# A change to a kernel

A Trainium2 kernel in raw Bass. Each change is traced through the code before it is run; then its result is given, and at the end why.

## The inputs

From the reference program:

~~~python
D_MODEL = 1024
BATCH = 1
SEQ = 1024
DEPTH = 1
CTX_LEN = 256
GRID_W = 64
ROPE_THETA = 10000.0
NORM_EPS = 1e-6
Q_BLOCK = 128
A_HEADS = 4
A_HEAD_DIM = 64
A_WIDTH = A_HEADS * 2 * A_HEAD_DIM
B_HEADS = 8
B_NOPE = 64
B_ROPE = 32
B_VDIM = 64
B_Q_RANK = 256
B_KV_RANK = 128
B_WIDTH = B_HEADS * B_VDIM
MIX_WIDTH = A_WIDTH + B_WIDTH
IN_WIDTH = 3 * A_WIDTH + B_Q_RANK + B_KV_RANK + B_ROPE
SPLIT_POINTS = (A_WIDTH, 2 * A_WIDTH, 3 * A_WIDTH, 3 * A_WIDTH + B_Q_RANK,
                3 * A_WIDTH + B_Q_RANK + B_KV_RANK)
FFN_HIDDEN = -(-8 * D_MODEL // (3 * 256)) * 256
HEAD_DIM = 128
DN_HEADS = D_MODEL // 256
DN_WIDTH = DN_HEADS * HEAD_DIM
CONV_WIDTH = 4
CHUNK = 64
SWA_GROUPS = ((128, 1), (512, 4), (2048, 16))
N_GROUPS = 3
SWA_HEADS = D_MODEL // 256
SWA_WIDTH = SWA_HEADS * HEAD_DIM
ROPE_DIM = HEAD_DIM // 4
ROPE_THETA_2 = 500000.0
N_BRANCHES = 2
EPS = 1e-6
NEG_INF = -1e30
IN_COLS = sum(IN_SIZES)
_drawn_inputs = setup_inputs
def setup_inputs(seed=0):
    out = dict(first_inputs(seed))
    for name, value in second_inputs(seed + 1).items():
        if name != "x":
            out[name + "_2"] = value
    return out
def setup_inputs(seed=0):
    import zlib
    import numpy as np
    out = dict(_drawn_inputs(seed))
    spreads = {}
    factors = {'b_ada': 4.157,
     'q_a_norm': 8.0,
     'kv_a_norm': 8.0,
     'w_q_up': 2.717,
     'diff_lambda': 4.982,
     'diff_subln': 5.815,
     'norm_w_2': 5.251,
     'dn_dt_bias_2': 8.0,
     'dn_norm_w_2': 8.0,
     'q_norm_w_2': 8.0,
     'k_norm_w_2': 8.0}
    for name, (base, spread) in spreads.items():
        noise = np.random.default_rng([zlib.crc32(name.encode()), seed]).standard_normal(out[name].shape)
        drawn = base * np.exp(spread * noise) if base else spread * noise
        out[name] = __import__('jax').numpy.asarray(drawn.astype(out[name].dtype))
    for name, factor in factors.items():
        out[name] = (out[name] * factor).astype(out[name].dtype)
    return out
~~~

## The kernel

This version passes the check below. Parts that the changes do not touch are left out, as marked.

~~~python
import math
from contextlib import ExitStack
import numpy as np
import concourse.bass as bass
from concourse import mybir
F32 = mybir.dt.float32
F32R = mybir.dt.float32r
ALU = mybir.AluOpType
ACT = mybir.ActivationFunctionType
AX_X = mybir.AxisListType.X
ds = bass.ds
P = 128
D = 1024
KT = D // P
LAT, CTX = 1024, 256
TOK = LAT + CTX
NQ = LAT // P
NKEY = TOK // P
BANK = 512
# ... lines 20 to 26 left out
SCALE_A = 64.0 ** -0.5
SCALE_B = 96.0 ** -0.5
SCALE_S = 128.0 ** -0.5
DN = 4
GROUPS = ((128, 1), (512, 4), (2048, 16))
PAD = 8
LEVELS = 7
# ... lines 34 to 38 left out
ROW_AT = {}
for _name, _n in ROWS:
    ROW_AT[_name] = sum(n for _, n in ROWS[:len(ROW_AT)])
# ... lines 42 to 64 left out
    for lv in range(1, LEVELS):
# ... lines 66 to 108 left out
def build(nc, t):
    ctx = ExitStack()
    sem = lambda name: ctx.enter_context(nc.semaphore(name))
# ... lines 112 to 120 left out
    level = [consts[:, 6 + n, :] for n in range(LEVELS)]
    pcol = at("pcol", 7808, 144)
# ... lines 123 to 158 left out
    pt = at("pt", A0 + 26112, TOK)
# ... lines 160 to 176 left out
    pt_b = at("pt_b", A0 + 27648, TOK)
# ... lines 178 to 203 left out
    qkv = at("qkv", A0, 12, LAT)
# ... lines 205 to 207 left out
    dn = at("dn", A0 + 40400, DN, LAT)
    heads = lambda name, n: at(name, A0 + n, DN, P)
    st_qkv = at("st_qkv", A0 + 12288, 12, P)
    eg, dc, db, u_t, a_t = (heads(n, 13824 + 512 * j) for j, n in enumerate(("eg", "dc", "db", "u_t", "a_t")))
    kbg, ktail, vbeta, qg = (heads(n, 16384 + 512 * j) for j, n in enumerate(("kbg", "ktail", "vbeta", "qg")))
    tt, tm, ym, u_s, w_t, v_new, state, o_n, gx, s_dec = (heads(n, 34816 + 512 * j) for j, n in enumerate(
# ... lines 214 to 223 left out
    g_c, e_gc, beta_eg, tail, o_ss = (at(n, A0 + 40328 + 8 * j, 4) for j, n in enumerate(("g_c", "e_gc", "beta_eg", "tail", "o_ss")))
# ... lines 225 to 250 left out
    ps = ctx.enter_context(nc.psum_tensor("ps", [P, 8 * BANK], F32))
    bank = lambda b, n=BANK: ps[:, b * BANK:b * BANK + n]
    x_scratch = nc.dram_tensor("x_scratch", [P, KT, LAT], F32, kind="Internal").ap()
    FREE = 1
# ... lines 255 to 288 left out
    dve_did, dve_link, dve_enter, dve_leave = chain(nc.vector, dve_step)
    act_did, act_link, act_enter, act_leave = chain(nc.scalar, act_step)
    norm_squared, norm_summed, norm_rooted, norm_scaled, norm_rounded, norm_finished = (
        sem(f"norm_{n}") for n in ("squared", "summed", "rooted", "scaled", "rounded", "finished"))
    norm_pieces = [0, 0]
    def norm(x, nk, pieces, u, rs, gain, shift, hi, lo, out=None):
        before, before_split = norm_pieces
# ... lines 296 to 299 left out
        def norm_act(act):
            for p, (o, n, which) in enumerate(pieces):
# ... lines 302 to 307 left out
                nc.scalar.activation(rs[:, 0:n], rs[:, 0:n], ACT.Exp, scale=-0.5).then_inc(norm_rooted, 1)
# ... lines 309 to 320 left out
        def norm_dve(dve):
            for p, (o, n, which) in enumerate(pieces):
# ... lines 323 to 337 left out
                nc.vector.tensor_tensor(view(lo, o, n), u[:, 0:nk, 0:n],
                                        view(hi, o, n).bitcast(F32), ALU.subtract).then_inc(norm_finished, 1)
        return norm_act, norm_pe, norm_dve, before
    eps_col = at("eps_col", 8600, 1)
# ... lines 342 to 354 left out
    def gemm(pe, m, s, hi, lo, pieces, first=None):
        pe.wait_ge(w_split[s], m + 1)
        for k in range(KT):
            for n_pass, (w, a) in enumerate(((w_hi, hi), (w_hi, lo), (w_lo, hi))):
# ... lines 359 to 362 left out
    two = lambda b: [(b, 0, 512), (b + 1, 512, 512)]
    three = lambda b: two(b) + [(b + 2, 1024, 256)]
    tmp_full, rope_done, rot_done = pair("tmp_full"), pair("rope_done"), pair("rot_done")
    v_full, v_turned, v_kept = pair("v_full"), pair("v_turned"), pair("v_kept")
    c_kept = sem("c_kept")
    q_staged, scores_ready, maxed, e_ready = sem("q_staged"), sem("scores_ready"), sem("maxed"), sem("e_ready")
    mixed, turned, pt_dve, pt_act = sem("mixed"), sem("turned"), sem("pt_dve"), sem("pt_act")
    o_kept = sem("o_kept")
    qb_staged, b_scores, b_maxed, b_e, b_turned = sem("qb_staged"), sem("b_scores"), sem("b_maxed"), sem("b_e"), sem("b_turned")
    b_pt0, b_pt1, b_pt2, b_av, b_kept = sem("b_pt0"), sem("b_pt1"), sem("b_pt2"), sem("b_av"), sem("b_kept")
    up_in, up_hi, up_split = sem("up_in"), sem("up_hi"), sem("up_split")
    kr_rot, vb_mm, vb_kept = sem("kr_rot"), sem("vb_mm"), sem("vb_kept")
    qb_mm, qb_tmp, qb_rot, qb_done, kb_mm, kb_kept = (sem(n) for n in ("qb_mm", "qb_tmp", "qb_rot", "qb_done", "kb_mm", "kb_kept"))
    cat_scaled, cat_turned, cat_taken, cat_rounded = sem("cat_scaled"), pair("cat_turned"), pair("cat_taken"), pair("cat_rounded")
# ... lines 377 to 386 left out
    w_out2_v = t["w_out_2"].rearrange("l (k p) n -> p (l k) n", p=P)
    x_rows, ctx_rows = t["x"].rearrange("b n d -> (b n) d"), t["ctx"].rearrange("b n d -> (b n) d")
    lam_summed, lam_exp, o_mm, att_ready = sem("lam_summed"), sem("lam_exp"), sem("o_mm"), sem("att_ready")
# ... lines 390 to 397 stand in the diff
    win_in, zs_in, pt_even, pt_odd = S("win_in", "zs_in", "pt_even", "pt_odd")
    split_hi = sem("split_hi")
    xp_in, y_stored = pair("xp_in"), pair("y_stored")
    A_TILES = A_HEADS * NQ
    y_mm, y_masked, z_mm, tt_new, t_new, uw_mm, uw_kept, ws_mm, v_new_ready = (
        scores_ready, maxed, e_ready, mixed, turned, pt_dve, pt_act, o_mm, o_kept)
    B_TILES = B_HEADS * NQ
    s_mm, s_masked, s_exp, so_mm, so_kept, so_scaled, so_turned, s_turned = (
        b_scores, b_maxed, b_e, b_av, b_kept, b_pt0, b_pt1, b_pt2)
    qk_in, qk_mm, qk_rooted, qk_done, vs_in, vs_turned, vs_done = (
        qb_mm, qb_rot, qb_tmp, qb_done, kb_mm, kb_kept, qb_staged)
    CAT_PAIRS = KT // 2
# ... lines 410 to 421 left out
    zeroed, w_rounded, wd_rounded = sem("zeroed"), pair("w_rounded"), pair("wd_rounded")
    block = ctx.enter_context(nc.Block())
    @block.sync
    def _(sp):
# ... lines 426 to 434 left out
        for name, n in ROWS:
# ... lines 436 to 438 left out
            sp.dma_start(param_rows[ROW_AT[name]:ROW_AT[name] + n, 0, :], src).then_inc(params_in, 16)
        sp.dma_start(param_rows[0:48, 1, :], t["conv_w_2"].rearrange("l j o (f n) -> (l j o f) n", n=P)).then_inc(params_in, 16)
        sp.dma_start(lam_in[:, :, :, :].rearrange("p a b n -> p (a b n)"),
                     t["diff_lambda"].rearrange("l a n -> l (a n)").broadcast_to([P, 256])).then_inc(small_in, 16)
        sp.dma_start(alog[:, :], t["dn_a_log_2"].broadcast_to([P, 4])).then_inc(small_in, 16)
        sp.dma_start(dtb[:, :], t["dn_dt_bias_2"].broadcast_to([P, 4])).then_inc(small_in, 16)
# ... lines 445 to 532 left out
        with sp.Fori(0, 4) as i:
            for s in range(2):
                chunk(i + M_OUT2, s, w_out2_v[:, :, ds(i * 256 + s * P, P)])
                sp.wait_ge(y_added[s], i + CAT_PAIRS + FREE)
                sp.dma_start(x_piece[:, s, :], x_scratch[:, ds(i * 2 + s, 1), :].rearrange("p k n -> p (k n)")).then_inc(xp_in[s], 16)
    @block.gpsimd
    def _(pool):
        for freed in (*rope_done, *v_kept, kv_turned, ops_ready, dn_kept, state_new, *y_stored, o_mm, b_kept, e_ready,
                      o_kept, b_e, *added):
            pool.sem_inc(freed, FREE)
        nc.gpsimd.memset(zero[:, :], 0.0).then_inc(zeroed, 1)
        pool.wait_ge(zeroed, 1)
        def split_chunk(m, s, raw, hi, lo, loaded, used, rounded, split):
            flat = lambda w: w[:, s, :, :].rearrange("p k n -> p (k n)")
# ... lines 547 to 570 left out
    def _(act):
        act.wait_ge(lam_summed, 1)
        nc.scalar.activation(lam_e[:, :], lam_e[:, :], ACT.Exp).then_inc(lam_exp, 1)
        act.wait_ge(params_turned, 2)
        nc.scalar.activation(pcol[:, 0:N_ROWS], bank(6, N_ROWS), ACT.Copy)
        nc.scalar.activation(pcol[:, CONV_AT:CONV_AT + 48], bank(7, 48), ACT.Copy).then_inc(pcol_ready, 1)
        act.wait_ge(pcol_ready, 1)
        nc.scalar.activation(silu_c[:, :, :].rearrange("p k w -> p w k"),
                             pcol[:, 48:64].rearrange("p (w k) -> p w k", w=2), ACT.Silu).then_inc(silu_ready, 1)
        with act.Fori(0, 5) as i:
            for s in range(2):
                act.wait_ge(x_turned[s], i + 1)
                nc.scalar.activation(xt5[:, 0:4, ds(i * 256 + s * P, P)],
                                     bank(2 * s).rearrange("p (k n) -> p k n", k=4), ACT.Copy).then_inc(xt_act[s], 1)
# ... lines 585 to 588 left out
        for m, keys, n0 in ((M_Q, False, 0), (M_K, True, 2)):
            with act.Fori(0, 2) as i:
                for s in range(2):
                    act.wait_ge(w_done[s], i + m + 1)
                    act.wait_ge(rope_done[s], i + n0 + FREE)
                    if keys:
                        nc.scalar.activation(k_a[:, ds(i * 2 + s, 1), LAT:TOK], bank(3 * s + 2, CTX).rearrange("p (k n) -> p k n", k=1), ACT.Copy)
                    nc.scalar.activation(rope_tmp[:, s, :], bank(3 * s, LAT), ACT.Copy).then_inc(tmp_full[s], 1)
        meet(act, "proj_q")
        with act.Fori(0, 2) as i:
            for s in range(2):
                act.wait_ge(w_done[s], i + M_V + 1)
                nc.scalar.activation(v_tmp[:, s, :], bank(3 * s, TOK), ACT.Copy).then_inc(v_full[s], 1)
        meet(act, "proj_v")
        for s in range(2):
            act.wait_ge(w_done[s], M_C + 1)
            nc.scalar.activation(cq[:, s, :], bank(3 * s, LAT), ACT.Copy).then_inc(c_kept, 1)
        for s, dst in enumerate((ckv[:, :], kr[0:BD, :])):
            act.wait_ge(w_done[s], M_C + 2)
            nc.scalar.activation(dst, ps[0:BD if s else P, 3 * s * BANK:3 * s * BANK + TOK], ACT.Copy)
        meet(act, "proj_c")
        def square_output(h, qt):
            act.wait_ge(o_kept, h * NQ + qt + 1 + FREE)
            nc.scalar.activation(sq_junk[:, qt % 2, :], att[:, qt, ds(h * P, P)], ACT.Square, accum_out=st_a[:, ds(h * NQ + qt, 1)])
# ... lines 613 to 619 stand in the diff
                act.wait_ge(maxed, h * NQ + qt + 1)
                for w in range(2):
                    last = nc.scalar.activation(e_a[:, qt % 2, w, :], ps[:, w * TOK:(w + 1) * TOK], ACT.Exp,
                                                bias=st_m[:, qt % 2, w:w + 1], scale=SCALE_A,
                                                accum_out=st_s[:, qt % 2, w:w + 1])
                last.then_inc(e_ready, 1)
                if qt >= 2:
                    square_output(h, qt - 2)
            take_transposes(NQ - 1)
# ... lines 629 to 637 left out
        nc.scalar.activation(kvup_hi[:, :], kvup_raw[:, :], ACT.Copy).then_inc(up_hi, 1)
        meet(act, "prep_b")
        for g in range(2):
            for h in range(4):
# ... lines 642 to 645 left out
                nc.scalar.activation(tmp_b[0:BD, h % 2, :], ps[0:BD, 0:LAT], ACT.Copy).then_inc(qb_tmp, 1)
                act.wait_ge(kb_mm, n + 1)
                nc.scalar.activation(k_b[0:NOPE, h, :], ps[0:NOPE, 4 * BANK:4 * BANK + TOK], ACT.Copy).then_inc(kb_kept, 1)
            meet(act, f"heads_b{g}")
            with act.Fori(0, 4) as h:
                act.wait_ge(b_kept, h * NQ + g * 32 + FREE)
# ... lines 652 to 659 stand in the diff
                    if qt:
                        take_transposes(qt - 1)
                    act.wait_ge(b_maxed, n + 1)
                    nc.scalar.activation(e_b[:, qt % 2, :], bank(b, TOK), ACT.Exp, bias=st_b[:, qt % 2, 0:1],
                                         scale=SCALE_B, accum_out=st_b[:, qt % 2, 1:2]).then_inc(b_e, 1)
                take_transposes(NQ - 1)
            meet(act, f"attn_b{g}")
        act_link(nc.scalar.activation(st_a[:, :], st_a[:, :], ACT.Ln, bias=eps_col[:, 0:1], scale=1.0 / P))
        nc.scalar.activation(st_a[:, :], st_a[:, :], ACT.Exp, scale=-0.5).then_inc(cat_scaled, 1)
        for f in range(KT):
            s = f % 2
            act.wait_ge(cat_taken[s], f // 2 + 1)
            nc.scalar.activation(cat_hi[:, f, :], cat_t[:, s, :], ACT.Copy).then_inc(cat_rounded[s], 1)
# ... lines 673 to 676 left out
        def gate_and_round(i):
# ... lines 678 to 681 left out
            for s in range(2):
                act.wait_ge(wd_done[1], i)
                act.wait_ge(up_mixed[s], i + 1)
                nc.scalar.activation(hid_hi[:, s, :], hid[:, s, :], ACT.Copy).then_inc(hid_rounded[s], 1)
# ... lines 686 to 694 left out
        with act.Fori(0, 6) as i:
            for s in range(2):
                act.wait_ge(w_done[s], i + M_DN + 1)
                act.wait_ge(conv_done[s], i + CAT_PAIRS)
                nc.scalar.activation(conv_in[:, s, PAD:PAD + LAT], bank(2 * s, LAT), ACT.Copy).then_inc(conv_full[s], 1)
# ... lines 700 to 709 left out
        nc.scalar.activation(w_ba_hi[:, :, :], w_ba[:, :, :], ACT.Copy).then_inc(ba_hi, 1)
        meet(act, "dn_proj")
        with act.Fori(0, 4) as i:
# ... lines 713 to 717 left out
            for s in range(2):
                act.wait_ge(d_summed[s], i + 1 + V_PAIRS)
                act_link(nc.scalar.activation(rs_d[:, s, :], bank(2 * s, LAT), ACT.Ln, bias=eps_col[:, 0:1], scale=float(P)))
                nc.scalar.activation(rs_d[:, s, :], rs_d[:, s, :], ACT.Exp, scale=-0.5).then_inc(d_rooted[s], 1)
            act_leave(2, 4)
        act.wait_ge(ba_kept, 1)
        nc.scalar.activation(beta[:, :, :], gb[:, :, 0:4], ACT.Exp, scale=-1.0)
        nc.scalar.activation(ealog[:, :], alog[:, :], ACT.Exp)
        act.wait_ge(g_abs, 1)
        nc.scalar.activation(g_e[:, :, :], g_e[:, :, :], ACT.Exp, scale=-1.0).then_inc(gb_exp, 1)
        act.wait_ge(g_one, 1)
# ... lines 729 to 756 stand in the diff
            def root(j):
                act.wait_ge(qk_mm, h * 6 + j + 1 + B_HEADS)
                act.wait_ge(qk_done, h * 6 + j + B_HEADS)
                act_link(nc.scalar.activation(rs_s[:, :], bank(4, LAT), ACT.Ln, bias=eps_col[:, 0:1]))
                nc.scalar.activation(rs_s[:, :], rs_s[:, :], ACT.Exp, scale=-0.5).then_inc(qk_rooted, 1)
            act.wait_ge(so_kept, h * NQ + B_TILES + FREE)
            for c in range(10):
                s = c % 2
                act.wait_ge(w_done[s], h * 5 + M_SWA + c // 2 + 1)
                if c < 6:
                    if c >= 2:
                        act.wait_ge(qk_done, h * 6 + c - 1 + B_HEADS)
                    norm_w = ROW_AT["q_norm_w_2"] + c
                    nc.scalar.activation(tmp_s[:, s, :], bank(2 * s, LAT), ACT.Copy, scale=pcol[:, norm_w:norm_w + 1])
                    nc.scalar.activation(sq_s[:, s, :], bank(2 * s, LAT), ACT.Square).then_inc(qk_in, 1)
                elif c < 9:
# ... lines 773 to 776 left out
                    nc.scalar.activation(tmp_s[:, s, :], bank(2 * s, LAT), ACT.Copy).then_inc(vs_in, 1)
# ... lines 778 to 782 left out
            for n in range(NQ):
# ... lines 784 to 786 left out
                nc.scalar.activation(s_m[:, s, 0:width], s_m[:, s, 0:width], ACT.Exp, bias=st_w[:, s, 4:5],
                                     accum_out=st_w[:, s, 5:6]).then_inc(s_exp, 1)
                for b in range(1, BATCHES[n], 2):
                    act.wait_ge(s_turned, h * ALL_BATCHES + sum(BATCHES[:n]) + b + 1 + B_TILES)
                    w = min(BANK, width - b * BANK)
                    nc.scalar.activation(pt_s[:, 1, 0:w], bank(5, w), ACT.Copy).then_inc(pt_odd, 1)
# ... lines 793 to 800 left out
        nc.scalar.activation(dn_hi[:, :, :], dn[:, :, :], ACT.Copy).then_inc(split_hi, 1)
        nc.scalar.activation(sw_hi[:, :, :], sw[:, :, :], ACT.Copy).then_inc(split_hi, 1)
# ... lines 803 to 810 left out
        with act.Fori(0, 4) as i:
            for s in range(2):
                act.wait_ge(y_turned[s], i + 1 + DOWNS)
                act.wait_ge(y_stored[s], i * 16 + FREE)
# ... lines 815 to 818 left out
        for s in range(2):
            act.wait_ge(y_stored[s], 64 + FREE)
    @block.vector
    def _(dve):
# ... lines 823 to 856 left out
        with dve.Fori(0, 2) as i:
            for s in range(2):
                dve.wait_ge(v_turned[s], i + 1)
                nc.vector.tensor_copy(v_a[:, :, ds(i * 256 + s * P, P)],
                                      bank(3 * s, TOK).rearrange("p (t n) -> p t n", n=P)).then_inc(v_kept[s], 1)
        meet(dve, "proj_v")
        dve.wait_ge(lam_exp, 1)
        nc.vector.scalar_tensor_tensor(minus_lam[:, :], lam_e[:, 1:2], -LAM_INIT, lam_e[:, 0:1], ALU.add, ALU.subtract)
# ... lines 865 to 867 left out
        with dve.Fori(0, A_HEADS) as h:
            dve_enter(h, 3 * NQ)
            dve.wait_ge(o_mm, h * NQ + FREE)
            for w in range(2):
# ... lines 872 to 881 stand in the diff
                                        None, ALU.mult).then_inc(o_kept, 1)
            for qt in range(NQ):
                s, n = qt % 2, h * NQ + qt
# ... lines 885 to 892 stand in the diff
                nc.vector.scalar_tensor_tensor(prob[:, s, :], e_a[:, s, 1, :], st_c[:, s, :], e_a[:, s, 0, :],
# ... lines 894 to 900 stand in the diff
        add_ada_bias(16, 48, ps[:, 7 * BANK + 384:7 * BANK + 448])
        dve.wait_ge(up_in, 64)
        norm_cq_dve(dve)
        norm_kv_dve(dve)
        dve.wait_ge(up_hi, 1)
        nc.vector.tensor_tensor(qup_lo[:, :, :], qup_raw[:, :, :], qup_hi[:, :, :].bitcast(F32), ALU.subtract)
        nc.vector.tensor_tensor(kvup_lo[:, :], kvup_raw[:, :], kvup_hi[:, :].bitcast(F32), ALU.subtract).then_inc(up_split, 1)
# ... lines 908 to 916 left out
        for g in range(2):
            for h in range(4):
# ... lines 919 to 922 left out
                dve.wait_ge(qb_rot, n + 1)
                dve_link(nc.vector.tensor_tensor(tmp_b[0:BD, h % 2, :], ps[0:BD, 2 * BANK:4 * BANK], sin_b[0:BD, :], ALU.mult))
                nc.vector.tensor_tensor(q_b[0:BD, h, :], q_b[0:BD, h, :], tmp_b[0:BD, h % 2, :], ALU.add).then_inc(qb_done, 1)
# ... lines 926 to 939 stand in the diff
                    nc.vector.tensor_scalar(att[:, qt, ds(h * 64 + 512 + g * 256, 64)], ps[:, t0:t0 + 64], st_b[:, s, 3:4], None, ALU.mult)\
                        .then_inc(b_kept, 1)
                for qt in range(NQ):
                    s, n = qt % 2, h * NQ + g * 32 + qt
                    dve.wait_ge(b_scores, n + 1)
# ... lines 945 to 953 stand in the diff
        dve.wait_ge(cat_scaled, 1)
        for qt in range(NQ):
            a = att[:, qt, 0:512].rearrange("p (h n) -> p h n", h=A_HEADS)
            last = nc.vector.tensor_tensor(a, a, st_a[:, :].rearrange("p (h q w) -> p h q w", q=NQ, w=1)[:, :, qt, :]
                                           .broadcast_to([P, A_HEADS, P]), ALU.mult)
# ... lines 959 to 1026 left out
        nc.vector.tensor_tensor(w_ba_lo[:, :, :], w_ba[:, :, :], w_ba_hi[:, :, :].bitcast(F32), ALU.subtract).then_inc(ba_split, 1)
# ... lines 1028 to 1030 left out
        for f0, scale in ((0, SCALE_S), (2, 1.0)):
            with dve.Fori(0, 2) as i:
                for s in range(2):
                    dve.wait_ge(d_rooted[s], i + f0 + 1 + V_PAIRS + FREE)
                    x = qkv[:, ds(i * 2 + 2 * f0 + s, 1), :].rearrange("p k n -> p (k n)")
                    nc.vector.scalar_tensor_tensor(x, x, scale, rs_d[:, s, :], ALU.mult, ALU.mult).then_inc(d_scaled[s], 1)
        per_head = lambda a: a[:, :].rearrange("p (c n) -> p c n", c=1).broadcast_to([P, 8, 4])
# ... lines 1038 to 1046 left out
        nc.vector.scalar_tensor_tensor(g_log[:, :, :], g_x[:, :, :], -1.0, per_head(ealog), ALU.mult, ALU.mult)
        nc.vector.memset(state[:, :, :], 0.0)
        meet(dve, "dn_l2")
        flat = lambda a: a[:, :, :].rearrange("p h n -> p (h n)")
        over_heads = lambda m: m.rearrange("p (h n) -> p h n", h=1).broadcast_to([P, DN, P])
# ... lines 1052 to 1059 stand in the diff
            dve.wait_ge(gc_mm, c + 1)
            dve_link(nc.vector.tensor_copy(g_c[:, :], bank(2, 4)))
# ... lines 1062 to 1067 stand in the diff
            dve_link(tt_(flat(db), bank(1), flat(dc), ALU.mult))
            dve.wait_ge(kk_mm, c + 1)
# ... lines 1070 to 1102 stand in the diff
            dve_enter(h, 6 * 3 + NQ * 3)
            def rotate(j):
                dst, s = (q_s if j < 3 else k_s)[:, j % 3, :], j % 2
                dve.wait_ge(qk_mm, h * 6 + j + 1 + B_HEADS)
# ... lines 1107 to 1116 left out
            def take_output(n):
                s, m = n % 2, h * NQ + n
                dve.wait_ge(s_exp, m + 1 + B_TILES + FREE)
# ... lines 1120 to 1175 left out
    def _(pe):
        def turn(dst, src, n=P):
            return nc.tensor.transpose(dst, src, ident[0:n, 0:n])
        pe.wait_ge(consts_in, 16)
        pe.wait_ge(params_in, 16 * (len(ROWS) + 1))
        turn(bank(6, N_ROWS), param_rows[0:N_ROWS, 0, :], N_ROWS).then_inc(params_turned, 1)
        turn(bank(7, 48), param_rows[0:48, 1, :], 48).then_inc(params_turned, 1)
# ... lines 1183 to 1207 left out
        for m, pieces, n0 in ((M_Q, two, 0), (M_K, three, 2)):
            with pe.Fori(0, 2) as i:
                for s in range(2):
                    pe.wait_ge(rope_done[s], i + n0 + FREE)
# ... lines 1212 to 1218 left out
        with pe.Fori(0, 2) as i:
            for s in range(2):
                pe.wait_ge(v_kept[s], i + FREE)
# ... lines 1222 to 1234 left out
        with pe.Fori(0, A_HEADS) as h:
            def scores(qt):
                pe.wait_ge(e_ready, h * NQ + qt + FREE)
                for w in range(2):
                    o = 0
                    while o < TOK:
                        c = w * TOK + o
                        n = min(TOK - o, BANK - c % BANK)
                        last = nc.tensor.matmul(ps[:, c:c + n], qs[:, w, qt * P:(qt + 1) * P], k_a[:, ds(h, 1), o:o + n],
                                                start=True, stop=True)
                        o += n
                last.then_inc(scores_ready, 1)
            def attend(qt):
                n = h * NQ + qt
                pe.wait_ge(mixed, n + 1)
                pe.wait_ge(o_kept, n + FREE)
# ... lines 1251 to 1257 stand in the diff
                    last = nc.tensor.matmul(ps[:, ds(h * 16 + 7 * BANK + 384 + qt * 2, 2)], ada_w2[:, qt % 2, k, :],
                                            silu_c[:, k, :], start=k == 0, stop=k == KT - 1)
                last.then_inc(ada_used[qt % 2], 1)
                for kt in range(NKEY):
                    last = nc.tensor.matmul(ps[:, 7 * BANK + 256:7 * BANK + 384], pt[:, kt * P:(kt + 1) * P],
                                            v_a[:, kt, ds(h * P, P)], start=kt == 0, stop=kt == NKEY - 1)
                last.then_inc(o_mm, 1)
# ... lines 1265 to 1288 left out
        for g in range(2):
# ... lines 1290 to 1315 left out
            with pe.Fori(0, 4) as h:
                def scores_b(qt):
                    pe.wait_ge(b_e, h * NQ + g * 32 + max(qt - 1, 0) + FREE)
                    for b, o in enumerate(range(0, TOK, BANK)):
                        n = min(BANK, TOK - o)
                        if b == 2:
                            pe.wait_ge(b_kept, h * NQ + g * 32 + max(qt - 1, 0) + FREE)
                        last = nc.tensor.matmul(bank(3 * (qt % 2) + b, n), qs_b[0:BD, qt * P:(qt + 1) * P],
                                                k_b[0:BD, ds(h, 1), o:o + n], start=True, stop=True)
                    last.then_inc(b_scores, 1)
                def attend_b(qt):
# ... lines 1327 to 1333 stand in the diff
                        last.then_inc(b_turned, 1)
                    for kt in (8, 9, *range(8)):
                        if kt % 4 == 0:
                            pe.wait_ge((b_pt0, b_pt1, b_pt2)[kt // 4], n + 1)
                        last = nc.tensor.matmul(ps[:, own:own + 64], pt_b[:, kt * P:(kt + 1) * P],
# ... lines 1339 to 1355 left out
        with pe.Fori(0, 4) as i:
            for s in range(2):
                pe.wait_ge(added[s], i + FREE)
# ... lines 1359 to 1409 left out
        for qt in range(NQ):
# ... lines 1411 to 1416 left out
        with pe.Fori(0, 4) as i:
            for s in range(2):
                pe.wait_ge(d_squared[s], i + 1 + V_PAIRS)
                pe.wait_ge(d_rooted[s], i + V_PAIRS + FREE)
                for b in range(2):
# ... lines 1422 to 1435 stand in the diff
            pe.wait_ge(staged, c + 1)
# ... lines 1437 to 1470 stand in the diff
                nc.tensor.matmul(bank(6)[:, h * P:(h + 1) * P], qg[:, h, :], state[:, h, :], start=True, stop=False)
# ... lines 1472 to 1481 stand in the diff
                s = c % 2
                if c < 6:
                    pe.wait_ge(qk_in, h * 6 + c + 1 + B_HEADS)
# ... lines 1485 to 1497 left out
            pe.wait_ge(so_kept, h * NQ + B_TILES + FREE)
# ... lines 1499 to 1512 left out
            def attend(n):
                m, tiles = h * NQ + n, window_tiles(n)
                pe.wait_ge(s_exp, m + 1 + B_TILES + FREE)
                pe.wait_ge(so_kept, m + B_TILES + FREE)
# ... lines 1517 to 1539 left out
                turn(bank(7, P), on_s[:, n % 2, :]).then_inc(so_turned, 1)
# ... lines 1541 to 1591 left out
~~~

## The check

Each version is built for the chip and then run in the instruction-level simulator with its race detector on. The run must end, and the outputs must be finite and agree with the reference within bounds. A version can fail by a data race, a semaphore race, a deadlock, NaN or inf, wrong values, a read of memory that it has not written, or a refusal by the build. The simulator fills memory that was never written with NaN and refuses most reads of bytes that still belong to an earlier tile.

## Change 1, to the kernel above

~~~diff
--- before.py
+++ after.py
@@ -390,8 +390,8 @@
     S = lambda *names: [sem(n) for n in names]
     spilled2, ba_in, ba_mm, ba_hi, ba_split, gb_exp = S("spilled2", "ba_in", "ba_mm", "ba_hi", "ba_split", "gb_exp")
     ba_kept, g_abs, g_one = S("ba_kept", "g_abs", "g_one")
-    staged, g_staged, gc_mm, gx_ready, eg_ready, e_done, kk_mm, kv_turned = S(
-        "staged", "g_staged", "gc_mm", "gx_ready", "eg_ready", "e_done", "kk_mm", "kv_turned")
+    staged, g_staged, gc_mm, gx_ready, e_done, kk_mm, kv_turned = S(
+        "staged", "g_staged", "gc_mm", "gx_ready", "e_done", "kk_mm", "kv_turned")
     tt_first, t_turned, t_kept, ops_ready = S("tt_first", "t_turned", "t_kept", "ops_ready")
     od_mm, state_mm, state_new = S("od_mm", "state_mm", "state_new")
     od_rooted, on_ready, on_turned, dn_kept = S("od_rooted", "on_ready", "on_turned", "dn_kept")
@@ -613,7 +613,7 @@
         with act.Fori(0, A_HEADS) as h:
             def take_transposes(qt):
                 act.wait_ge(turned, h * NQ + qt + 1)
-                nc.scalar.activation(pt[:, 512:1024], bank(6), ACT.Copy).then_inc(pt_act, 1)
+                nc.scalar.activation(pt[:, :], ps[:, 5 * BANK:5 * BANK + TOK], ACT.Copy).then_inc(pt_act, 1)
             for qt in range(NQ):
                 if qt:
                     take_transposes(qt - 1)
@@ -652,8 +652,10 @@
                 nc.scalar.activation(qs_b[0:BD, :], q_b[0:BD, ds(h, 1), :].rearrange("p k n -> p (k n)"), ACT.Copy)\
                     .then_inc(qb_staged, 1)
                 def take_transposes(qt):
-                    act.wait_ge(b_turned, h * 24 + g * 96 + qt * 3 + 1)
-                    nc.scalar.activation(pt_b[:, 0:512], bank(6), ACT.Copy).then_inc(b_pt0, 1)
+                    for j, (k0, k1, t0) in enumerate(((1024, 1280, (2 + 3 * (qt % 2)) * BANK + 256),
+                                                      (0, 512, 6 * BANK), (512, 1024, 7 * BANK))):
+                        act.wait_ge(b_turned, h * 24 + g * 96 + qt * 3 + j + 1)
+                        nc.scalar.activation(pt_b[:, k0:k1], ps[:, t0:t0 + k1 - k0], ACT.Copy).then_inc((b_pt2, b_pt0, b_pt1)[j], 1)
                 for qt in range(NQ):
                     n = h * NQ + g * 32 + qt
                     b = 3 * (qt % 2)
@@ -729,28 +731,35 @@
         nc.scalar.activation(g_e[:, :, :], g_e[:, :, :], ACT.Ln).then_inc(gb_exp, 1)
         meet(act, "dn_l2")
         flat = lambda a: a[:, :, :].rearrange("p h n -> p (h n)")
-        with act.Fori(0, NQ) as c:
-            act_enter(c, 2)
+        def root_output(c):
+            act.wait_ge(od_mm, c)
+            for h in range(DN):
+                last = nc.scalar.activation(u_s[:, h, :], bank(6)[:, h * P:(h + 1) * P], ACT.Square, accum_out=o_ss[:, h:h + 1])
+            act_link(last)
+            act_link(nc.scalar.activation(o_ss[:, :], o_ss[:, :], ACT.Ln, bias=eps_col[:, 0:1], scale=1.0 / P))
+            nc.scalar.activation(o_ss[:, :], o_ss[:, :], ACT.Exp, scale=-0.5).then_inc(od_rooted, 1)
+        def delta_chunk(c, first):
             act.wait_ge(kv_turned, c + FREE)
             act.wait_ge(ops_ready, c + FREE)
             nc.scalar.activation(st_qkv[:, :, :], qkv[:, :, ds(c * P, P)], ACT.Copy).then_inc(staged, 1)
+            if not first:
+                root_output(c)
             act.wait_ge(gx_ready, c + 1)
             nc.scalar.activation(flat(eg), bank(0), ACT.Exp)
             nc.scalar.activation(e_gc[:, :], g_c[:, :], ACT.Exp)
-            nc.scalar.activation(tail[:, :], tail[:, :], ACT.Exp).then_inc(eg_ready, 1)
+            nc.scalar.activation(tail[:, :], tail[:, :], ACT.Exp)
             nc.scalar.activation(flat(dc), flat(gx), ACT.Exp).then_inc(e_done, 1)
             act.wait_ge(t_turned, c + 1)
             nc.scalar.activation(flat(tm), bank(7), ACT.Copy).then_inc(t_kept, 1)
             act.wait_ge(uw_mm, c + 1 + A_TILES)
             nc.scalar.activation(flat(u_s), bank(3), ACT.Copy)
             nc.scalar.activation(flat(w_t), bank(4), ACT.Copy).then_inc(uw_kept, 1)
-            act.wait_ge(od_mm, c + 1)
-            for h in range(DN):
-                last = nc.scalar.activation(u_s[:, h, :], bank(6)[:, h * P:(h + 1) * P], ACT.Square, accum_out=o_ss[:, h:h + 1])
-            act_link(last)
-            act_link(nc.scalar.activation(o_ss[:, :], o_ss[:, :], ACT.Ln, bias=eps_col[:, 0:1], scale=1.0 / P))
-            nc.scalar.activation(o_ss[:, :], o_ss[:, :], ACT.Exp, scale=-0.5).then_inc(od_rooted, 1)
-            act_leave(2, NQ)
+        delta_chunk(0, True)
+        with act.Fori(1, NQ) as c:
+            act_enter(c - 1, 2)
+            delta_chunk(c, False)
+            act_leave(2, NQ - 1)
+        root_output(NQ)
         meet(act, "delta")
         with act.Fori(0, DN) as h:
             act_enter(h, 6)
@@ -872,10 +881,6 @@
                 a, b = 64 * w, 64 * w + 64
                 last = nc.vector.tensor_copy(qs[a:b, w, :], q_a[a:b, ds(h, 1), :].rearrange("p k n -> p (k n)"))
             last.then_inc(q_staged, 1)
-            def take_transposes(qt):
-                dve.wait_ge(turned, h * NQ + qt + 1)
-                nc.vector.tensor_copy(pt[:, 0:512], bank(5))
-                nc.vector.tensor_copy(pt[:, 1024:1280], bank(7, 256)).then_inc(pt_dve, 1)
             def take_output(qt):
                 dve.wait_ge(o_mm, h * NQ + qt + 1 + FREE)
                 nc.vector.tensor_scalar(att[:, qt, ds(h * P, P)], ps[:, 7 * BANK + 256:7 * BANK + 384], st_r[:, qt % 2, 0:1],
@@ -885,8 +890,6 @@
                 dve.wait_ge(scores_ready, n + 1)
                 dve_link(nc.vector.tensor_reduce(st_x[:, s, :], ps[:, 0:2 * TOK].rearrange("p (w n) -> p w n", w=2), AX_X, ALU.max))
                 nc.vector.tensor_scalar(st_m[:, s, :], st_x[:, s, :], -SCALE_A, None, ALU.mult).then_inc(maxed, 1)
-                if qt:
-                    take_transposes(qt - 1)
                 dve.wait_ge(e_ready, n + 1 + FREE)
                 dve_link(nc.vector.reciprocal(st_r[:, s, :], st_s[:, s, :]))
                 dve_link(nc.vector.tensor_scalar(st_c[:, s, :], st_r[:, s, 1:2], st_s[:, s, 0:1], minus_lam[:, 0:1], ALU.mult, ALU.mult))
@@ -894,7 +897,6 @@
                                                ALU.mult, ALU.add).then_inc(mixed, 1)
                 if qt:
                     take_output(qt - 1)
-            take_transposes(NQ - 1)
             take_output(NQ - 1)
             dve_leave(3 * NQ, A_HEADS)
         meet(dve, "attn_a")
@@ -926,14 +928,9 @@
             meet(dve, f"heads_b{g}")
             with dve.Fori(0, 4) as h:
                 dve_enter(h, 2 * NQ)
-                def take_transposes(qt):
-                    dve.wait_ge(b_turned, h * 24 + g * 96 + qt * 3 + 2)
-                    nc.vector.tensor_copy(pt_b[:, 512:1024], bank(7)).then_inc(b_pt1, 1)
-                    dve.wait_ge(b_turned, h * 24 + g * 96 + qt * 3 + 3)
-                    t0 = (2 + 3 * (qt % 2)) * BANK + 256
-                    nc.vector.tensor_copy(pt_b[:, 1024:1280], ps[:, t0:t0 + 256]).then_inc(b_pt2, 1)
                 def take_output(qt):
                     s = qt % 2
+                    dve.wait_ge(b_e, h * NQ + g * 32 + qt + 1 + FREE)
                     dve_link(nc.vector.reciprocal(st_b[:, s, 3:4], st_b[:, s, 1:2]))
                     dve.wait_ge(b_av, h * NQ + g * 32 + qt + 1)
                     t0 = (2 + 3 * s) * BANK
@@ -945,9 +942,7 @@
                     dve_link(nc.vector.tensor_reduce(st_b[:, s, 2:3], bank(3 * s, TOK), AX_X, ALU.max))
                     nc.vector.tensor_scalar(st_b[:, s, 0:1], st_b[:, s, 2:3], -SCALE_B, None, ALU.mult).then_inc(b_maxed, 1)
                     if qt:
-                        take_transposes(qt - 1)
                         take_output(qt - 1)
-                take_transposes(NQ - 1)
                 take_output(NQ - 1)
                 dve_leave(2 * NQ, 4)
             meet(dve, f"attn_b{g}")
@@ -1052,8 +1047,15 @@
         over_cols = lambda a: a.rearrange("p (h n) -> p h n", n=1).broadcast_to([P, DN, P])
         in_heads = lambda b: bank(b).rearrange("p (h n) -> p h n", h=DN)
         tt_ = nc.vector.tensor_tensor
-        with dve.Fori(0, NQ) as c:
-            dve_enter(c, 8)
+        def normalise_output(c):
+            dve.wait_ge(od_rooted, c)
+            tt_(o_n[:, :, :], in_heads(6), over_cols(o_ss[:, :]), ALU.mult).then_inc(on_ready, 1)
+        def gate_output(c):
+            dve.wait_ge(on_turned, c)
+            z = dn[:, :, ds(c * P - P, P)]
+            norm_w = pcol[:, ROW_AT["dn_norm_w_2"]:ROW_AT["dn_norm_w_2"] + 1]
+            nc.vector.scalar_tensor_tensor(z, in_heads(7), norm_w, z, ALU.mult, ALU.mult).then_inc(dn_kept, 1)
+        def delta_chunk(c, first):
             dve.wait_ge(kv_turned, c + FREE)
             nc.vector.tensor_copy(g_st[:, 0:4], g_log[:, ds(c, 1), :].rearrange("p c n -> p (c n)"))
             nc.vector.tensor_copy(g_st[:, 4:8], beta[:, ds(c, 1), :].rearrange("p c n -> p (c n)")).then_inc(g_staged, 1)
@@ -1062,6 +1064,8 @@
             dve_did(tt_(tail[:, :], in_heads(0)[:, :, P - 1], g_c[:, :], ALU.subtract))
             dve_link(tt_(gx[:, :, :], over_cols(g_c[:, :]), in_heads(0), ALU.subtract))
             nc.vector.tensor_scalar(flat(gx), flat(gx), 0.0, -1.0, ALU.max, ALU.mult).then_inc(gx_ready, 1)
+            if not first:
+                normalise_output(c)
             dve.wait_ge(e_done, c + 1)
             dve_link(tt_(dc[:, :, :], dc[:, :, :], over_heads(tri), ALU.mult))
             dve_did(tt_(beta_eg[:, :], g_st[:, 4:8], e_gc[:, :], ALU.mult))
@@ -1070,33 +1074,40 @@
             dve_link(tt_(flat(u_t), bank(3), flat(db), ALU.mult))
             dve_link(tt_(ym[:, :, :], u_t[:, :, :], over_heads(level[0]), ALU.mult))
             tt_(tt[:, :, :], over_heads(ident), ym[:, :, :], ALU.subtract).then_inc(tt_first, 1)
+            if not first:
+                gate_output(c)
             tt_(flat(a_t), bank(4), flat(dc), ALU.mult)
             dve.wait_ge(kv_turned, c + 1 + FREE)
             tt_(kbg[:, :, :], in_heads(5), over_cols(beta_eg[:, :]), ALU.mult)
             tt_(ktail[:, :, :], in_heads(5), over_cols(tail[:, :]), ALU.mult)
             tt_(vbeta[:, :, :], in_heads(6), over_cols(g_st[:, 4:8]), ALU.mult)
             tt_(qg[:, :, :], st_qkv[:, 0:4, :], eg[:, :, :], ALU.mult).then_inc(ops_ready, 1)
+            tt_(s_dec[:, :, :], state[:, :, :], over_cols(eg[:, :, P - 1]), ALU.mult)
             for lv in range(1, LEVELS):
-                n = c * (LEVELS - 1) + lv
-                dve.wait_ge(y_mm, n + A_TILES)
-                tt_(ym[:, :, :], in_heads(0), over_heads(level[lv]), ALU.mult).then_inc(y_masked, 1)
-                dve.wait_ge(z_mm, n + A_TILES + FREE)
-                tt_(flat(tt), flat(tt), bank(1), ALU.subtract).then_inc(tt_new, 1)
-                if lv < LEVELS - 1:
-                    tt_(flat(tm), flat(tm), bank(2), ALU.subtract).then_inc(t_new, 1)
-            tt_(s_dec[:, :, :], state[:, :, :], over_cols(eg[:, :, P - 1]), ALU.mult)
+                n = c * 2 * (LEVELS - 1) + 2 * (lv - 1)
+                two_heads = lambda a, g: a[:, 2 * g:2 * g + 2, :]
+                product = lambda b, g: bank(b)[:, 2 * g * P:(2 * g + 2) * P].rearrange("p (h n) -> p h n", h=2)
+                for g in range(2):
+                    dve.wait_ge(y_mm, n + g + 1 + A_TILES)
+                    tt_(two_heads(ym, g), product(3 * g, g), level[lv].rearrange("p (h n) -> p h n", h=1).broadcast_to([P, 2, P]),
+                        ALU.mult).then_inc(y_masked, 1)
+                for g in range(2):
+                    dve.wait_ge(z_mm, n + g + 1 + A_TILES + FREE)
+                    if lv < LEVELS - 1:
+                        tt_(two_heads(tm, g), two_heads(tm, g), product(3 * g + 2, g), ALU.subtract).then_inc(t_new, 1)
+                    tt_(two_heads(tt, g), two_heads(tt, g), product(3 * g + 1, g), ALU.subtract).then_inc(tt_new, 1)
             dve.wait_ge(uw_kept, c + 1 + A_TILES)
             dve.wait_ge(ws_mm, c + 1 + A_TILES + FREE)
             tt_(flat(v_new), flat(u_s), bank(5), ALU.subtract).then_inc(v_new_ready, 1)
             dve.wait_ge(state_mm, c + 1)
             tt_(flat(state), flat(s_dec), bank(7), ALU.add).then_inc(state_new, 1)
-            dve.wait_ge(od_rooted, c + 1)
-            tt_(o_n[:, :, :], in_heads(6), over_cols(o_ss[:, :]), ALU.mult).then_inc(on_ready, 1)
-            dve.wait_ge(on_turned, c + 1)
-            z = dn[:, :, ds(c * P, P)]
-            norm_w = pcol[:, ROW_AT["dn_norm_w_2"]:ROW_AT["dn_norm_w_2"] + 1]
-            nc.vector.scalar_tensor_tensor(z, in_heads(5), norm_w, z, ALU.mult, ALU.mult).then_inc(dn_kept, 1)
-            dve_leave(8, NQ)
+        delta_chunk(0, True)
+        with dve.Fori(1, NQ) as c:
+            dve_enter(c - 1, 8)
+            delta_chunk(c, False)
+            dve_leave(8, NQ - 1)
+        normalise_output(NQ)
+        gate_output(NQ)
         meet(dve, "delta")
         dve.wait_ge(win_in, 48)
         with dve.Fori(0, DN) as h:
@@ -1251,7 +1262,6 @@
                 for kt in range(NKEY):
                     last = turn(ps[:, 5 * BANK + kt * P:5 * BANK + (kt + 1) * P], prob[:, qt % 2, kt * P:(kt + 1) * P])
                 last.then_inc(turned, 1)
-                pe.wait_ge(pt_dve, n + 1)
                 pe.wait_ge(pt_act, n + 1)
                 pe.wait_ge(ada_in[qt % 2], h * 64 + (qt // 2 + 3) * 16)
                 for k in range(KT):
@@ -1327,7 +1337,7 @@
                     n = h * NQ + g * 32 + qt
                     own = (2 + 3 * (qt % 2)) * BANK
                     pe.wait_ge(b_e, n + 1 + FREE)
-                    for t0, k0, k1 in ((6 * BANK, 0, 4), (7 * BANK, 4, 8), (own + 256, 8, 10)):
+                    for t0, k0, k1 in ((own + 256, 8, 10), (6 * BANK, 0, 4), (7 * BANK, 4, 8)):
                         for kt in range(k0, k1):
                             last = turn(ps[:, t0 + (kt - k0) * P:t0 + (kt - k0 + 1) * P],
                                         e_b[:, qt % 2, kt * P:(kt + 1) * P])
@@ -1422,14 +1432,20 @@
                     last = nc.tensor.matmul(bank(2 * s + b), ones_mean, sq_d[:, s, b * BANK:(b + 1) * BANK], start=True, stop=True)
                 last.then_inc(d_summed[s], 1)
         meet(pe, "dn_l2")
-        def per_head(b, lhs, rhs, start=True, stop=True):
+        def per_head(b, lhs, rhs, which=range(DN)):
+            for h in which:
+                last = nc.tensor.matmul(bank(b)[:, h * P:(h + 1) * P], lhs(h), rhs(h), start=True, stop=True)
+            return last
+        pairs = (range(0, 2), range(2, 4))
+        of = lambda a: lambda h: a[:, h, :]
+        def turn_output(c):
+            pe.wait_ge(on_ready, c)
+            pe.wait_ge(state_new, c + FREE)
             for h in range(DN):
-                last = nc.tensor.matmul(bank(b)[:, h * P:(h + 1) * P], lhs(h), rhs(h), start=start, stop=stop)
-            return last
-        of = lambda a: lambda h: a[:, h, :]
-        with pe.Fori(0, NQ) as c:
+                last = turn(bank(7)[:, h * P:(h + 1) * P], o_n[:, h, :])
+            last.then_inc(on_turned, 1)
+        def delta_chunk(c, first):
             pe.wait_ge(g_staged, c + 1)
-            pe.wait_ge(y_masked, c * (LEVELS - 1) + A_TILES)
             per_head(0, lambda h: g_st[:, h:h + 1].broadcast_to([P, P]), lambda h: tri)
             per_head(1, lambda h: g_st[:, 4 + h:5 + h].broadcast_to([P, P]), lambda h: ident)
             nc.tensor.matmul(bank(2, 4), tri, g_st[:, 0:4], start=True, stop=True).then_inc(gc_mm, 1)
@@ -1437,34 +1453,35 @@
             key = lambda h: st_qkv[:, 4 + h, :]
             per_head(3, key, key)
             per_head(4, key, lambda h: st_qkv[:, h, :]).then_inc(kk_mm, 1)
-            pe.wait_ge(dn_kept, c + FREE)
+            if not first:
+                turn_output(c)
             for b, g in ((5, 4), (6, 8)):
                 for h in range(DN):
                     last = turn(bank(b)[:, h * P:(h + 1) * P], st_qkv[:, g + h, :])
             last.then_inc(kv_turned, 1)
             pe.wait_ge(tt_first, c + 1)
-            pe.wait_ge(state_new, c + FREE)
+            pe.wait_ge(dn_kept, c + FREE)
             for h in range(DN):
                 last = turn(bank(7)[:, h * P:(h + 1) * P], tt[:, h, :])
             last.then_inc(t_turned, 1)
+            pe.wait_ge(t_kept, c + 1)
+            pe.wait_ge(ops_ready, c + 1 + FREE)
             for lv in range(1, LEVELS):
-                n = c * (LEVELS - 1) + lv
-                if lv == 1:
-                    pe.wait_ge(t_kept, c + 1)
-                else:
-                    pe.wait_ge(t_new, c * (LEVELS - 2) + lv - 1 + A_TILES)
-                if lv == 1:
-                    pe.wait_ge(ops_ready, c + 1 + FREE)
-                per_head(0, of(u_t), of(tm)).then_inc(y_mm, 1)
-                pe.wait_ge(y_masked, n + A_TILES)
-                last = per_head(1, of(ym), of(tt))
-                if lv < LEVELS - 1:
-                    last = per_head(2, of(tt), of(ym))
-                last.then_inc(z_mm, 1)
-            pe.wait_ge(tt_new, c * (LEVELS - 1) + LEVELS - 1 + A_TILES)
+                for g in range(2):
+                    if lv > 1:
+                        pe.wait_ge(t_new, c * 2 * (LEVELS - 2) + 2 * (lv - 2) + g + 1 + A_TILES)
+                    per_head(3 * g, of(u_t), of(tm), pairs[g]).then_inc(y_mm, 1)
+                for g in range(2):
+                    pe.wait_ge(y_masked, c * 2 * (LEVELS - 1) + 2 * (lv - 1) + g + 1 + A_TILES)
+                    last = per_head(3 * g + 1, of(ym), of(tt), pairs[g])
+                    if lv < LEVELS - 1:
+                        last = per_head(3 * g + 2, of(tt), of(ym), pairs[g])
+                    last.then_inc(z_mm, 1)
+            pe.wait_ge(tt_new, c * 2 * (LEVELS - 1) + 2 * (LEVELS - 1) + A_TILES)
             per_head(3, of(tt), of(vbeta))
             per_head(4, of(kbg), of(tt)).then_inc(uw_mm, 1)
             pe.wait_ge(uw_kept, c + 1 + A_TILES)
+            pe.wait_ge(state_new, c + FREE)
             per_head(5, of(w_t), of(state)).then_inc(ws_mm, 1)
             pe.wait_ge(v_new_ready, c + 1 + A_TILES + FREE)
             for h in range(DN):
@@ -1472,10 +1489,10 @@
                 last = nc.tensor.matmul(bank(6)[:, h * P:(h + 1) * P], a_t[:, h, :], v_new[:, h, :], start=False, stop=True)
             last.then_inc(od_mm, 1)
             per_head(7, of(ktail), of(v_new)).then_inc(state_mm, 1)
-            pe.wait_ge(on_ready, c + 1)
-            for h in range(DN):
-                last = turn(bank(5)[:, h * P:(h + 1) * P], o_n[:, h, :])
-            last.then_inc(on_turned, 1)
+        delta_chunk(0, True)
+        with pe.Fori(1, NQ) as c:
+            delta_chunk(c, False)
+        turn_output(NQ)
         meet(pe, "delta")
         with pe.Fori(0, DN) as h:
             def after(c):
~~~

### Trace

1. The hunks, in order:
   - Semaphore list: `eg_ready` is dropped.
   - ACT attention A: one copy of `ps[:, 5*BANK:5*BANK+TOK]` (banks 5, 6 and half of 7) into all of `pt`, raising `pt_act`.
   - ACT attention B: three copies from `own+256` and banks 6 and 7 into `pt_b`, raising `b_pt2, b_pt0, b_pt1`.
   - ACT delta: `root_output` moves to the next chunk, chunk 0 is peeled, and the `eg_ready` increment goes.
   - DVE attention A: `take_transposes` goes, with its `turned` wait and its `pt_dve` increment.
   - DVE attention B: `take_transposes` goes, and a `b_e` wait is added.
   - DVE delta: the output steps are deferred, gate_output reads bank 7, levels are split into two head pairs, and `s_dec` is earlier.
   - PE attention A: the `pt_dve` wait goes.
   - PE attention B: the order of transposes changes.
   - PE delta: pair matmuls in banks 0 to 5, `turn_output` into bank 7, and moved waits.

2. `eg_ready`: no printed line of the new version waits on it. The old DVE read `eg` and `e_gc` after `wait_ge(e_done, c + 1)`, whose increment sits on a later ACT instruction. That use closes.

3. Attention A, bank 7: can ACT read `0:256` while DVE reads `256:384`? The skill page on PSUM says two engines in one bank and quadrant collide even on reads. For tile n, PE waits `o_kept >= n + FREE` before transposing, so take_output(n-1) has finished (n = 5: value 6, one being the initial increment). ACT then copies after `turned >= n+1`. PE waits `pt_act >= n+1` before the matmuls that raise `o_mm`, and DVE reads only after `o_mm`. For n = 0, 5 and 31 this is a strict alternation. Scores occupy 2*1280 = 2560 columns, exactly banks 0 to 4, so bank 5 is not shared.

4. Attention A, `prob`: the removed DVE `turned` wait protected slot `s` from being rewritten. At qt = 2 slot 0 is rewritten; at the end of qt = 1 DVE ran `take_output(0)`, waiting for `o_mm`, which follows the transposes of tile 0. At qt = 7 take_output(5) gives the same cover. ACT's copy is legal: fp32 PSUM to SBUF, 1280 columns on both sides.

5. Attention B: transposes now raise `b_turned` in the order own, 6, 7, and ACT waits `+1, +2, +3` in the same order. The matmuls run kt = 8, 9, 0..7; at 8 the wait is `b_pt2`, at 0 `b_pt0`, at 4 `b_pt1`. The `own` bank receives output only after `b_pt2`, thus after ACT has read it. Banks 6 and 7 are rewritten only after the earlier tile's waits on `b_pt0` and `b_pt1`. Each of these semaphores still gains 32 over the phase.
   The softmax sum `st_b[:, s, 1:2]` was previously ordered through `b_turned`; the new `b_e >= n + 1 + FREE` orders it directly.

6. The removed increment must also be followed through names. The code has:
   `y_mm, y_masked, z_mm, tt_new, t_new, uw_mm, uw_kept, ws_mm, v_new_ready = (scores_ready, maxed, e_ready, mixed, turned, pt_dve, pt_act, o_mm, o_kept)`.
   Thus `uw_mm` is `pt_dve`. Delta waits are offset by `A_TILES = 4 * 8 = 32`. Does every one of these semaphores still arrive with 32?
   - `scores_ready`, `maxed`, `mixed`, `turned`, `pt_act`: one increment per tile, 32.
   - `e_ready`, `o_mm`, `o_kept`: 32 plus FREE, 33.
   - `pt_dve`: its increment was `nc.vector.tensor_copy(pt[:, 1024:1280], bank(7, 256)).then_inc(pt_dve, 1)`, now removed. The initial FREE list does not hold it. It arrives with 0.

7. Could hidden lines supply the missing 32? In the old version attention A gave exactly 32 by eight tiles in four trips, and the delta wait at c = 0 was 33, met by PE's first increment. The base was fully accounted for by the removed line, and the printed diff adds no other increment.

8. Delta chunk 0, up to that wait. ACT stages, computes the exponentials and copies bank 7 to `tm`, raising `t_kept`. PE enters the levels after `t_kept >= 1` and `ops_ready >= 2`.
   Level 1: banks 0 and 3 give `y_mm` 33 and 34; DVE waits 33 and 34, masks, and `y_masked` reaches 33 and 34. PE writes banks 1, 2 and 4, 5; `z_mm` reaches 34 and 35; DVE waits 34 and 35.
   Level 2: PE waits `t_new` 33 and 34, both raised at level 1. Middle level 4: n = 6, so `y_mm` is 39 and 40 on both sides. Level 6: n = 10, with `y_mm` 43 and 44, and the last `t_new` wait is 2*4+1+1+32 = 42, matching 10 increments through level 5. `tt_new` ends at 44, equal to PE's wait of 12 + 32.

9. Banks 3, 4 and 5 in the levels: the DVE reads of bank 3 (`u_t`), 4 (`a_t`) and 5 (`kbg`, `ktail`) all precede the `ops_ready` increment, which PE has waited for. A rewrite of bank 0 at level 2 waits `t_new`, later on DVE than the masking read. `tt` written at level 1 precedes DVE's `y_masked` at level 2. No conflict stands before the end of the levels.

10. PE then issues banks 3 and 4 and raises `uw_mm` from 0 to 1. ACT stands at `act.wait_ge(uw_mm, c + 1 + A_TILES)`, which is `>= 33`. PE next waits `uw_kept >= 33`; `pt_act` holds 32 and only ACT's copies after its own wait can raise it. DVE waits `uw_kept >= 33` too. The three engines form a closed wait: even all eight chunks would bring `uw_mm` only to 8.

11. The deferred output: `act_enter(c - 1, 2)` with `act_leave(2, NQ - 1)` shifts the two links per trip, and `root_output(NQ)` follows. `turn_output` waits `state_new >= c + FREE` before bank 7 is reused. These lie beyond the stop in chunk 0 and cannot be met first.

12. Weighing: attention A and B close by their handshakes, and the level counters agree. The missing base of 32 on `pt_dve`, read under the name `uw_mm`, is certain on every schedule and stops the run in chunk 0 of the delta phase. The forecast is a hang.

Verdict before the run: it deadlocks (chance of passing: 3 in 100).

### Result

The version deadlocked.

~~~text
DeadlockException: Deadlock detected!
simulate(): machine quiescent with 7 timeline(s) still parked — deadlock:
  Core 0: ACT waits for PE, PE waits for ACT.
  The program has branches, so an instruction said to be still to come may never run.
  Core 0: ACT is stuck at I-1771 (Activation, kernel.py:755): pt_dve (Sem162) is 1 and must be >= 33. PE I-8406 (Matmult, kernel.py:1437) would add 1, but comes 153 instructions after I-8190, where PE is stuck.
  Core 0: PE is stuck at I-8190 (EventSemaphore, just before kernel.py:1437): pt_act (Sem163) is 32 and must be >= 33. ACT I-1772 (Activation, kernel.py:756) would add 1, but comes 1 instruction after I-1771, where ACT is stuck; 1 more instruction would add to it.
  Core 0: SP is stuck at I-504 (DMACopy, kernel.py:517): phase_end (Sem100) is 54 and must be >= 57. ACT I-1829 (Drain, just after kernel.py:740) would add 1, but comes 36 instructions after I-1771, where ACT is stuck; 14 more instructions would add to it.
  Core 0: DVE is stuck at I-3622 (EventSemaphore, just before kernel.py:1101): pt_act (Sem163) is 32 and must be >= 33. ACT I-1772 (Activation, kernel.py:756) would add 1, but comes 1 instruction after I-1771, where ACT is stuck; 1 more instruction would add to it.
  Core 0: PL is stuck at I-822 (EventSemaphore, just before kernel.py:549): w_loaded_0 (Sem101) is 688 and must be >= 704. SP I-508 (DMACopy, kernel.py:428) would add 16, but comes 3 instructions after I-504, where SP is stuck; 11 more instructions would add to it.
~~~

## Trying a fix

Steps 6 and 10 found this. The message shows `pt_dve`, alias `uw_mm`, at 1 against 33, and `pt_act`, alias `uw_kept`, at 32. A repair must drop the lost base of 32 from ACT's wait, the only printed wait on `uw_mm`; restoring increments would serve nothing.

~~~diff
--- before.py
+++ after.py
@@ -752,5 +752,5 @@
             act.wait_ge(t_turned, c + 1)
             nc.scalar.activation(flat(tm), bank(7), ACT.Copy).then_inc(t_kept, 1)
-            act.wait_ge(uw_mm, c + 1 + A_TILES)
+            act.wait_ge(uw_mm, c + 1)
             nc.scalar.activation(flat(u_s), bank(3), ACT.Copy)
             nc.scalar.activation(flat(w_t), bank(4), ACT.Copy).then_inc(uw_kept, 1)
~~~

PE's first `uw_mm` increment now meets ACT's wait of 1, and chunk 7 needs 8. PE cannot raise the next count before `uw_kept`, which follows ACT's wait, so no increment races. `pt_act` keeps its base of 32. The risk is a fault hidden behind the stop: the deferred output in banks 6 and 7, the link counts of the peeled loops, or a left-out use of a doubled counter. The printed handshakes recount cleanly. Chance of passing: 85 in 100.

The patched version passed the check.

The run confirms that the lowered target cures the fault, and that the deferred output and peeled loops pass; the patched version was not run on a chip. No order is added and no part of the change is given up. "A repair must drop the lost base of 32 from ACT's wait" is false: 32 restored increments before delta would also meet the old wait.

## Why change 1 failed

A wait's target must not exceed the increments that can really come before it; this follows from the code and the message. Before the change, attention A's DVE copies brought exactly the base that ACT's later wait includes. A chip would hang too: the Trainium skill's page on debugging hangs lists unsatisfiable semaphore waits as a cause.

The trace in hindsight. The forecast before the first run was right, and by the real cause. Step 6 decided it by expanding the alias tuple and counting what each semaphore brings into delta; step 7 closed the possibility of a hidden base.

Step 10 is false in "The three engines form a closed wait": the cycle has two engines, ACT and PE. DVE waits for ACT, and neither of the two stuck waits needs DVE. Step 5's "still gains 32 over the phase" holds only for one of the two `g` groups; over all of attention B each of `b_pt0`, `b_pt1` and `b_pt2` gains 64, which is `B_TILES`.

The run reached delta chunk 0, so attention A and B did not deadlock, as the handshakes in steps 3 to 5 foretold. The deferred output of step 11 was not run in the failing version; the patched version leaves it unchanged and passes.

To carry over. When a change removes an increment, look for every other name bound to that semaphore and recount later waits whose constants include the earlier phase's total, here `A_TILES`.
